# A change to a kernel

A Trainium2 kernel in Tile. Each change is traced through the code before it is run; then its result is given, and at the end why.

## The inputs

From the reference program:

~~~python
D_MODEL = 1024
BATCH = 1
SEQ = 512
DEPTH = 2
HEAD_DIM = 64
Q_BLOCK = 128
MIX_W = 512
N_BRANCH = 4
SWA_HEADS = 8
SWA_KV_HEADS = 2
SWA_WINDOW = 128
CONV_K = 3
NSA_HEADS = 8
NSA_KV_HEADS = 2
CMP_BLOCK = 32
CMP_STRIDE = 16
CMP_HIDDEN = 256
SEL_BLOCK = 64
SEL_TOPK = 16
NSA_WINDOW = 512
RET_HEADS = 4
RET_QK_DIM = 64
RET_V_DIM = 128
RET_CHUNK = 128
ROPE_BASE = 10000.0
D_FF = 2816
EPS = 1e-6
SWA_Q = SWA_HEADS * HEAD_DIM
SWA_KV = SWA_KV_HEADS * HEAD_DIM
NSA_Q = NSA_HEADS * HEAD_DIM
NSA_KV = NSA_KV_HEADS * HEAD_DIM
RET_QK = RET_HEADS * RET_QK_DIM
RET_V = RET_HEADS * RET_V_DIM
IN_WIDTHS = (
    SWA_Q, SWA_KV, SWA_KV,
    MIX_W, MIX_W, MIX_W,
    NSA_Q, NSA_KV, NSA_KV, NSA_KV, NSA_KV, NSA_KV, NSA_KV,
    NSA_HEADS * 3,
    RET_QK, RET_QK, RET_V, RET_V,
    N_BRANCH * D_MODEL,
)
IN_TOTAL = sum(IN_WIDTHS)
SPLIT_POINTS = tuple(int(v) for v in np.cumsum(IN_WIDTHS)[:-1])
kernel_name = "hybrid_parallel_gated_swa_conv_nsa_retention"
~~~

The reference program's inputs, by name, type and shape:

~~~text
x: float32 [1, 512, 1024]
ffn1_norm: float32 [2, 1024]
ffn1_w_gate: float32 [2, 1024, 2816]
ffn1_w_up: float32 [2, 1024, 2816]
ffn1_w_down: float32 [2, 2816, 1024]
mix_norm: float32 [2, 1024]
w_in: float32 [2, 1024, 9240]
merge_gate_bias: float32 [2, 4096]
swa_q_gain: float32 [2, 64]
swa_k_gain: float32 [2, 64]
swa_sinks: float32 [2, 8]
conv_w: float32 [2, 3, 1, 512]
nsa_q_gain: float32 [2, 64]
nsa_k_gain: float32 [2, 3, 64]
cmp_pos_k: float32 [2, 32, 64]
cmp_pos_v: float32 [2, 32, 64]
cmp_wk1: float32 [2, 2048, 256]
cmp_wk2: float32 [2, 256, 64]
cmp_wv1: float32 [2, 2048, 256]
cmp_wv2: float32 [2, 256, 64]
ret_norm_gain: float32 [2, 512]
w_branch: float32 [2, 4, 512, 1024]
w_out: float32 [2, 1024, 1024]
ffn2_norm: float32 [2, 1024]
ffn2_w_gate: float32 [2, 1024, 2816]
ffn2_w_up: float32 [2, 1024, 2816]
ffn2_w_down: float32 [2, 2816, 1024]
~~~

## The kernel

This version passes the check below. Parts that the changes do not touch are left out, as marked.

~~~python
import math
from contextlib import ExitStack
import numpy as np
import concourse.bass as bass
import concourse.tile as tile
from concourse import mybir
F32 = mybir.dt.float32
F32R = mybir.dt.float32r
I32 = mybir.dt.int32
AF = mybir.ActivationFunctionType
OP = mybir.AluOpType
AX = mybir.AxisListType
T = 512
D = 1024
NT = T // 128
KT = D // 128
# ... lines 17 to 28 left out
_CW = dict(ident=128, causal=512, band=256, cmpm=NT * 32, xi=RH, zeta=RH, decay=2, half=32, empty=NT,
           dmask=RH * 128, cos=NT * 32, sin=NT * 32)
_CM = sum(_CW[k] for k in ("causal", "band", "cmpm", "xi", "zeta", "decay", "half", "empty"))
def _consts():
# ... lines 33 to 48 left out
    half = 32
    inv = f(10000.0) ** (-np.arange(half, dtype=f) / f(half))
    ang = (np.arange(T, dtype=f)[:, None] * inv[None, :]).astype(f)
    for nm, v in (("cos", np.cos(ang)), ("sin", np.sin(ang))):
        c[nm] = v.reshape(NT, 128, half).transpose(1, 0, 2).reshape(128, -1)
# ... lines 54 to 58 left out
    c["half"] = np.pad(np.stack([p < 64, p >= 64], 1), ((0, 0), (0, 30)))
    return np.ascontiguousarray(np.concatenate([c[k].astype(f) for k in _CW], 1))
def body(tc, ins, out):
    nc = tc.nc
    pe, dve, act, pool, sp = nc.tensor, nc.vector, nc.scalar, nc.gpsimd, nc.sync
    L = ins["w_in"].shape[0]
    es = ExitStack()
    cp = es.enter_context(tc.tile_pool(name="cp", bufs=1))
    wp = es.enter_context(tc.tile_pool(name="wp", bufs=2))
    pp = es.enter_context(tc.tile_pool(name="pp", bufs=1, space=bass.MemoryType.PSUM))
    def mm_t():
        return pp.tile([128, 512], F32, name="mm", tag="mm", bufs=3)
    def sc_t():
        return pp.tile([128, 512], F32, name="sc", tag="sc", bufs=2)
    def tp_t():
        return pp.tile([128, 512], F32, name="tp", tag="tp", bufs=2)
    def pv_t():
        return pp.tile([128, 512], F32, name="pv", tag="pv", bufs=1)
    def fv(ap):
        return ap.bitcast(F32)
    ident = cp.tile([128, 128], F32, name="ident")
    act.dma_start(ident, ins["consts"][:, :128])
    C = {}
    ones = cp.tile([128, 128], F32, name="ones")
    dve.memset(ones, 1.0)
    xf = ins["x"].rearrange("b t d -> (b t) d")
# ... lines 85 to 99 stand in the diff
            v = fp.tile([128, 128], F32, name="z", tag="z", bufs=2)
            o0 = o = L * KT if names[0] == "mix_norm" else 0
            for nm in names:
                a = ins[nm]
                if nm == "conv_w":
                    a = a.rearrange("l k o (c p) -> (l k o c) p", p=128)
                elif nm.startswith("cmp"):
# ... lines 107 to 109 left out
                (act if first else sp).dma_start(v[o - o0:o - o0 + a.shape[0], :], a)
                VO[nm] = o
                o += a.shape[0]
            n = o - o0
            ps = tp_t()
            pe.transpose(ps[:, :n], v[:n, :], ident[:n, :n])
            dve.tensor_copy(vec[:, o0:o], ps[:, :n])
# ... lines 117 to 129 stand in the diff
            h = [small([128, NT], name="ssh", bufs=2) for _ in range(2)]
            for c in range(2):
                act.activation(junk, xin[c][:, i], AF.Square, accum_out=h[c][:, 0:1])
            dve.tensor_tensor(ss[:, i:i + 1], h[0][:, 0:1], h[1][:, 0:1], op=OP.add)
        norm_end(ss)
    def vcol(nm, i):
        v = vec1 if nm in ("ffn1_norm", "mix_norm", "ffn2_norm", "merge_gate_bias") else vec2
# ... lines 137 to 143 stand in the diff
        dve.tensor_scalar(i, i, -1, 0x5F3759DF, op0=OP.mult, op1=OP.add)
        hv = small([parts, n], F32, "rs_h", 2)
        dve.tensor_scalar(hv, v, -0.5, None, op0=OP.mult)
        y = i.bitcast(F32)
        for k in range(3):
            t = small([parts, n], F32, "rs_t", 2)
            dve.tensor_tensor(t, y, y, op=OP.mult)
            dve.tensor_tensor(t, t, hv, op=OP.mult)
            yn = small([parts, n], F32, f"rs_y{k}", 2)
            dve.scalar_tensor_tensor(yn, t, 1.5, y, op0=OP.add, op1=OP.mult)
            y = yn
        return y
    def raw_t():
        if ph.get("half") is not None:
            r, ph["half"] = ph["half"], None
            return r
        r = wp.tile([128, 4096], F32, name="raw", tag="raw", bufs=2)
        ph["half"] = r[:, 2048:]
        return r[:, :2048]
    def load_pair(wg, wu, p):
        ph["half"] = None
        raw = wp.tile([128, 4096], F32, name="raw", tag="raw", bufs=2).rearrange("p (w k n) -> p w k n", w=2, k=KT)
# ... lines 166 to 180 stand in the diff
    def load(src, k, n):
        raw = raw_t()[:, :k * n].rearrange("p (k n) -> p k n", k=k)
        sp.dma_start(raw, src.rearrange("(k p) n -> p k n", p=128))
        return raw
    def dot(ps, w, a, ks, first, last, n=0):
        whi, wlo = w
        ahi, alo = a
        passes = []
        for kw, ka in ks:
            passes += [(whi[:, kw], ahi[:, ka]), (whi[:, kw], alo[:, ka]), (wlo[:, kw], ahi[:, ka])]
        for j, (x, y) in enumerate(passes):
            pe.matmul(ps, x, y, start=first and j == 0, stop=last and j == len(passes) - 1)
    def weights_fm(src, col0, ntiles, k=KT):
        j = 0
        while j < ntiles:
            m = min(2, ntiles - j)
            raw = ph["raws"].pop(0) if ph["raws"] else load(src[:, col0 + j * 128:col0 + (j + m) * 128], k, m * 128)
            for s in range(m):
                yield split(raw[:, :, s * 128:(s + 1) * 128], (k, 128))
            j += m
    st, ph = {}, {}
    xd = es.enter_context(tc.tile_pool(name="xd", bufs=1, space=bass.MemoryType.DRAM))
    def enter(key, side):
        ph[key + "_cm"] = tc.tile_pool(name=key, bufs=1, side=side, reuse_waits="tile")
        ph[key] = ph[key + "_cm"].__enter__()
# ... lines 206 to 211 stand in the diff
        return cp.tile([128, 2048], F32R, name="E", tag="E", bufs=3)
    def new_norm(comb=False):
        shape = [128, 4, 4, 256] if comb else [128, KT, T]
        st["hi"] = cp.tile(shape, F32R, name="Ahi", tag="Ahi")
        st["lo"] = cp.tile(shape, F32R, name="Alo", tag="Alo")
        st["acc"] = ph["fp"].tile([128, T], F32, name="acc", tag="acc", bufs=1)
        st["order"], ph["sq"] = [], False
# ... lines 219 to 245 stand in the diff
    def factor(u, s, c):
        if u < 4:
            return st["lo" if s else "hi"][:, c, u]
        return st["e"][u - 4][:, s, c]
    def split_in(d, gain):
        XT = ph["XT"]
        act.activation(st["hi"][:, d], XT[:, d], AF.Copy, scale=gain)
        dve.scalar_tensor_tensor(st["lo"][:, d], XT[:, d], gain, fv(st["hi"][:, d]), op0=OP.mult, op1=OP.subtract)
    def norm_in(d, gain, comb=False):
        XT = ph["XT"]
        (comb_in if comb else split_in)(d, gain)
        if not ph["sq"]:
            ph["sq"] = True
            act.activation(st["acc"], XT[:, d], AF.Square)
# ... lines 260 to 266 stand in the diff
            for i in range(NT):
                pe.matmul(ss[:, i:i + 1], st["acc"][:, i * 128:(i + 1) * 128], ones[:, 0:1], start=True, stop=True)
        v = small([128, NT], name="nv", bufs=1)
        dve.tensor_scalar(v, ss, 1.0 / D, EPS, op0=OP.mult, op1=OP.add)
        y = rsqrt(v, NT)
        rc = small([128, NT], name="rc", bufs=1)
        dve.tensor_copy(rc, y)
        dg = ph["fp"].tile([128, T], F32, name="z", tag="z", bufs=2)
        for i in range(NT):
            dve.tensor_scalar(dg[:, i * 128:(i + 1) * 128], ident, rc[:, i:i + 1], None, op0=OP.mult)
        ps = tp_t()
        for i in range(NT):
            s = slice(i * 128, (i + 1) * 128)
            pe.matmul(ps[:, s], ones, dg[:, s], start=True, stop=True)
# ... lines 281 to 405 stand in the diff
        for k, w in list(_CW.items())[1:]:
            if o < _CM:
                C[k] = cst[:, o:o + w]
            o += w
        def p_t():
            return aq.tile([128, 512], F32, name="P", tag="P", bufs=9)
        gt = mp.tile([128, 264], F32, name="gt")
        gq = mp.tile([128, 512], F32, name="w2", tag="w2", bufs=6)
        G, o, oq = {}, 0, 0
        for nm, a in (("swa_q", ins["swa_q_gain"][l]), ("swa_k", ins["swa_k_gain"][l]),
                      ("nsa_q", ins["nsa_q_gain"][l]), ("nsa_k", ins["nsa_k_gain"][l].rearrange("a b -> (a b)")),
                      ("sink", ins["swa_sinks"][l])):
            n = a.shape[0]
# ... lines 419 to 424 left out
            sp.dma_start(G[nm], bass.AP(tensor=a.tensor, offset=a.offset, ap=[[0, 128], [1, n]]))
        dve.tensor_tensor(G["swa_k"], G["swa_k"], G["swa_q"], op=OP.mult)
        nk3 = G["nsa_k"].rearrange("p (a b) -> p a b", a=3)
        dve.tensor_tensor(nk3, nk3, G["nsa_q"][:, None, :].to_broadcast([128, 3, HD]), op=OP.mult)
        nsink = small([128, 8], name="nsink", bufs=1)
        dve.tensor_scalar(nsink, G["sink"], -1.0, None, op0=OP.mult)
        rck = small([128, NT], name="rck", bufs=1)
        dve.tensor_scalar(rck, rc, -0.125, None, op0=OP.mult)
        rkd = small([128, NT], name="rkd", bufs=1)
        dve.tensor_scalar(rkd, rc, 0.125, None, op0=OP.mult)
        r2 = small([128, NT], name="r2", bufs=1)
        dve.tensor_tensor(r2, rc, rc, op=OP.mult)
# ... lines 437 to 443 stand in the diff
            return aq.tile([128, 512], F32, name="ks", tag="ks", bufs=2)
        mark, pv_last = {}, [None]
# ... lines 446 to 452 stand in the diff
                ps = mm_t()
                dot(ps, w, A, ks, True, True)
                yield ps
        def proj_tm(col0, n, between=None):
            ps = [mm_t(), mm_t(), mm_t(), pv_t()]
            for k0 in range(0, KT, 4):
                raw = load(w_in[k0 * 128:(k0 + 4) * 128, col0:col0 + n], 4, n)
                for k1 in range(0, 4, 2):
                    whi, wlo = split(raw[:, k1:k1 + 2, :], (2, n))
                    for i in range(NT):
                        ts = slice(i * 128, (i + 1) * 128)
                        for k in range(2):
                            kk = k0 + k1 + k
                            p = [(A[0][:, kk, ts], whi[:, k]), (A[1][:, kk, ts], whi[:, k]), (A[0][:, kk, ts], wlo[:, k])]
                            for j, (a, w) in enumerate(p):
                                pe.matmul(ps[i][:, :n], a, w, start=kk == 0 and j == 0, stop=kk == KT - 1 and j == 2)
# ... lines 469 to 471 left out
        def conv():
            yh, yl = y_tiles()
            R2 = mp.tile([128, T], F32, name="th", tag="th", bufs=2)
            dve.tensor_tensor(R2, R, R, op=OP.mult)
            gx, gb_, gc = (proj_fm(o_, 4) for o_ in (O_BX, O_BB, O_BC))
            for j0 in (0, 2):
                zs, ys = [], []
                for j in (j0, j0 + 1):
                    z = w2()
                    dve.tensor_tensor(z, next(gx), R2, op=OP.mult)
                    zs.append(z)
                for j, z in zip((j0, j0 + 1), zs):
                    dve.tensor_tensor(z, next(gc), z, op=OP.mult)
                    y = w2()
                    act.activation(y, z, AF.Copy, scale=vcol("conv_w", (l * 3 + 2) * 4 + j))
                    for k in (1, 2):
                        dve.scalar_tensor_tensor(y[:, k:], z[:, :T - k], vcol("conv_w", (l * 3 + 2 - k) * 4 + j), y[:, k:], op0=OP.mult, op1=OP.add)
                    dve.tensor_tensor(y, y, R, op=OP.mult)
                    ys.append(y)
                for j, y in zip((j0, j0 + 1), ys):
                    dve.tensor_tensor(y, next(gb_), y, op=OP.mult)
                    act.activation(yh[:, j], y, AF.Copy)
                    dve.tensor_tensor(yl[:, j], y, fv(yh[:, j]), op=OP.subtract)
            return yh, yl
        def merge(b, y, perm, done=None):
            yh, yl = y
            wb = ins["w_branch"][l, b]
            gen = weights_fm(w_in, O_MG + b * D, KT)
            th = []
            def gate(d):
                ps = mm_t()
                dot(ps, next(gen), A, ks, True, True)
                z = mp.tile([128, T], F32, name="th", tag="th", bufs=2)
                dve.tensor_tensor(z, ps, R, op=OP.mult)
                act.activation(z, z, AF.Tanh, scale=0.5, bias=vcol("merge_gate_bias", (l * 4 + b) * KT + d))
                return z
            for c in range(2):
                raw = raw_t().rearrange("p (k n) -> p k n", k=4)
                cs = slice(c * 512, (c + 1) * 512)
                loaded = False
                for d in range(4 * c, 4 * c + 4):
                    z = gate(d)
                    if not loaded:
                        loaded = True
                        if perm:
                            for g in range(2):
                                sp.dma_start(raw[g * 64:(g + 1) * 64], wb[g * 256:(g + 1) * 256, cs].rearrange("(r d) n -> d r n", d=64))
                        else:
                            sp.dma_start(raw, wb[:, cs].rearrange("(k p) n -> p k n", p=128))
                    s = d - 4 * c
                    whi, wlo = split(raw[:, :, s * 128:(s + 1) * 128], (4, 128))
                    ps = mm_t()
                    for k in range(4):
                        for j, (x, v) in enumerate(((whi, yh), (whi, yl), (wlo, yh))):
                            pe.matmul(ps, x[:, k], v[:, k], start=k == 0 and j == 0, stop=k == 3 and j == 2)
                    if merge.first:
                        dve.scalar_tensor_tensor(merged[:, d], z, 1.0, ps, op0=OP.add, op1=OP.mult)
                    else:
                        dve.scalar_tensor_tensor(z, z, 1.0, ps, op0=OP.add, op1=OP.mult)
# ... lines 531 to 534 left out
        merge.first = True
# ... lines 536 to 540 left out
        def retention(ps_q, ps_k, ps_v, ps_g):
# ... lines 542 to 592 left out
            for i in range(NT):
# ... lines 594 to 617 left out
                for h in range(RH):
                    hs = slice(h * 128, (h + 1) * 128)
# ... lines 620 to 622 left out
                if i < NT - 1:
# ... lines 624 to 627 left out
                    for h in range(RH):
                        rows, c = slice((h % 2) * 64, (h % 2) * 64 + 64), h // 2
                        src = ps[rows, c * 128:(c + 1) * 128]
# ... lines 631 to 644 left out
                for h in range(RH):
                    hs = slice(h * 128, (h + 1) * 128)
# ... lines 647 to 653 left out
        def q_prep(col0, between=None):
            qT, sqs = [], []
            for c, ps in enumerate(proj_fm(col0, 4)):
                sq = w2()
# ... lines 658 to 660 left out
                for h in range(2):
                    src = ps[h * 64:(h + 1) * 64]
# ... lines 663 to 669 left out
                pe.matmul(ps[c * 32:(c + 1) * 32], C["half"], sqs[c], start=True, stop=True, tile_position=(0, c * 32))
            sq = w2()
# ... lines 672 to 684 left out
        def k_scale(src, y, gains, dst):
# ... lines 686 to 690 left out
            hi, lo = (dst[:, s].rearrange("p a (r d) -> p a r d", r=2) for s in range(2))
            act.activation(hi.bitcast(F32R), b, AF.Copy)
            dve.tensor_tensor(lo.bitcast(F32R), b, hi, op=OP.subtract)
        def kv_prep(pk, nt, gains):
# ... lines 695 to 699 left out
            for i in range(NT):
                src = pk[i][:, :256 * nt].rearrange("p (y w n) -> p y w n", y=nt, w=2)
# ... lines 702 to 704 left out
                sq = w2()[:, :128 * nt].rearrange("p (y n) -> p y n", y=nt)
# ... lines 706 to 730 left out
        def soft_g(g, i, qT, rr, kT, s0, n, mask, wts, sink):
            nm = small([128, 4], name="nm", bufs=4)
            dn = small([128, 4], name="dn", bufs=4)
            P = []
# ... lines 735 to 748 left out
            if wts is not None:
# ... lines 750 to 753 left out
        def pv_acc(pv, P, nblk, V, first, last):
            def turn(j):
                pts = []
                for g in range(2):
                    ps = tp_t()
                    for r in range(4):
                        pe.transpose(ps[:, r * 128:(r + 1) * 128], P[4 * g + r][:, j * 128:(j + 1) * 128], ident)
                    pt = aq.tile([128, 512], F32, name="PT", tag="PT", bufs=3)
                    act.activation(pt, ps, AF.Copy)
                    pts.append(pt)
                return pts
            pts = turn(0)
            for j in range(nblk):
                nxt = turn(j + 1) if j + 1 < nblk else None
                for g in range(2):
                    pv_last[0] = pe.matmul(pv[g * 64:(g + 1) * 64], V(g, j), pts[g], start=first and j == 0, stop=last and j == nblk - 1)
                pts = nxt
        def swa_prep():
            return q_prep(O_AQ) + kv_prep(proj_tm(O_AK, 256), 1, [G["swa_k"]])
        def swa(qT, rr, V, kT):
            y = y_tiles()
            for i in range(NT):
                s0, n = (max(i - 1, 0) * 128, 256 if i else 128)
                mask = C["band"] if i else C["band"][:, 128:]
                P = soft(i, qT, rr, kT[0], s0, n, mask, None, True)
                pv = pv_t()
# ... lines 780 to 784 left out
        def compress():
            pos = ("cmp_pos_k", "cmp_pos_v")
            w1 = (ins["cmp_wk1"][l], ins["cmp_wv1"][l])
            H = sc_t()
            Zs = []
            for a, ps in enumerate(proj_fm(O_KC, 2)):
                Zt = b4().rearrange("p (g t) -> p g t", g=2)
                for g in range(2):
                    s = slice(g * 64, g * 64 + 64)
                    dve.tensor_tensor(Zt[0:64, g, :], ps[s], R[s], op=OP.mult)
                    dve.tensor_tensor(Zt[64:128, g, 0:T - 1], ps[s, 1:T], R[s, 1:T], op=OP.mult)
                Z = b4().rearrange("p (m g n) -> p m g n", m=16, g=2)
                dve.memset(Z[:, :, :, 31:32], 0.0)
                for g in range(2):
                    src = bass.AP(tensor=Zt.tensor, offset=Zt[:, g, :].offset, ap=[Zt.ap[0], [2, 16], [16, 31]])
                    pe_ = vec2[:, VO[pos[a]] + l * 16:VO[pos[a]] + l * 16 + 16]
                    dve.tensor_tensor(Z[:, :, g, 0:31], src, pe_[:, :, None].to_broadcast([128, 16, 31]), op=OP.add)
                Zs.append(Z)
            yield None
            for a in range(2):
                for m0 in range(0, 16, 8):
                    raw = load(w1[a][m0 * 128:(m0 + 8) * 128, :], 8, 256)
                    for m in range(m0, m0 + 8):
                        par = m % 2
                        pe.matmul(H[par * 64:(par + 1) * 64, a * 256:(a + 1) * 256], Zs[a][:, m].rearrange("p g n -> p (g n)"), raw[:, m - m0], start=m < 2, stop=m >= 14)
                    yield None
            hh, t = w2()[:, :256], w2()[:, :256]
            for a in range(2):
                rows, cs = slice(a * 64, (a + 1) * 64), slice(a * 256, (a + 1) * 256)
                act.activation(hh[rows], H[64:128, cs], AF.Copy)
                dve.tensor_tensor(hh[rows], H[0:64, cs], hh[rows], op=OP.add)
            dve.tensor_tensor(t, hh, hh, op=OP.mult)
            dve.tensor_scalar(t, t, 0.044715, 1.0, op0=OP.mult, op1=OP.add)
            dve.tensor_tensor(t, t, hh, op=OP.mult)
            act.activation(t, t, AF.Tanh, scale=math.sqrt(2.0 / math.pi))
            dve.scalar_tensor_tensor(t, t, 1.0, hh, op0=OP.add, op1=OP.mult)
            ps = tp_t()
            for c in range(2):
# ... lines 823 to 829 stand in the diff
            for a in range(2):
                for c in range(2):
                    pe.matmul(ps[0:64, a * 64:(a + 1) * 64], hT[:, c, a * 64:(a + 1) * 64], w2t[:, a, c], start=c == 0, stop=c == 1)
            kc = w2()[0:64, 0:128]
            act.activation(kc, ps[0:64, 0:128], AF.Copy)
            vb = mp.tile([64, 128], F32, name="vb")
# ... lines 836 to 840 left out
            sq = w2()[0:64, 0:64]
            s1 = small([64, 1], name="kss1", bufs=1)
            act.activation(sq, kc[:, 0:64], AF.Square, accum_out=s1)
            dve.tensor_scalar(s1, s1, 1.0 / HD, EPS, op0=OP.mult, op1=OP.add)
            k_scale(kc[:, None, 0:64], rsqrt(s1, 1, 64), [nk3[:, 0]], stk)
            kcT = mp.tile([128, 2, 64], F32R, name="kcT")
            ps = tp_t()
            for s in range(2):
                pe.transpose(ps[:, s * 64:(s + 1) * 64], stk[:, s, 0], ident[:64, :64])
            act.activation(kcT.rearrange("p g (s n) -> p g s n", s=2), ps[:, 0:128].rearrange("p (s g n) -> p g s n", s=2, g=2), AF.Copy)
            yield kcT, vb
        def nsa(gates):
# ... lines 853 to 860 left out
            for i in range(NT):
                n = (i + 1) * 128
                pv = pv_t()
                ps = sc_t()
# ... lines 865 to 868 left out
                dve.tensor_tensor(x, sh[:, :, 1], cm[:, i, None, :].to_broadcast([128, 8, 32]), op=OP.add)
                dve.tensor_tensor(x, sh[:, :, 0], x, op=OP.add)
                dve.tensor_tensor(x, x, rr[:, i, :, None].to_broadcast([128, 8, 32]), op=OP.mult)
                nm = small([128, 8], name="cnm", bufs=2)
                dve.tensor_reduce(nm, x, axis=AX.X, op=OP.min)
                dve.tensor_scalar(nm, nm, C["empty"][:, i:i + 1], None, op0=OP.min)
                dve.tensor_tensor(x, x, nm[:, :, None].to_broadcast([128, 8, 32]), op=OP.subtract)
                xf_ = x.rearrange("p h n -> p (h n)")
                act.activation(xf_, xf_, AF.Exp, scale=-1.0)
                dn = small([128, 8], name="cdn", bufs=2)
                dve.tensor_reduce(dn, x, axis=AX.X, op=OP.add)
# ... lines 880 to 884 left out
                for g in range(2):
                    dve.tensor_tensor(pc[:, :, g], x[:, 4 * g:4 * g + 4], w[:, 4 * g:4 * g + 4, None].to_broadcast([128, 4, 32]), op=OP.mult)
                ps = tp_t()
                for r in range(4):
                    pe.transpose(ps[0:64, r * 128:(r + 1) * 128], pc[:, r].rearrange("p g n -> p (g n)"), ident)
                pt = aq.tile([128, 512], F32, name="PT", tag="PT", bufs=3)
                act.activation(pt[0:64], ps[0:64], AF.Copy)
                pe.matmul(pv, vb, pt[0:64], start=True, stop=False)
                mask = C["causal"][:, 512 - n:]
                for ty in range(2):
                    P = soft(i, qT, rr, kT[ty], 0, n, mask, g3[:, i, :, 1 + ty], False)
# ... lines 896 to 900 left out
        st["rch"] = rch
# ... lines 902 to 905 left out
        with tc.issue_after(mark["swa"].ins):
            yd, gates = retention(lambda: proj_tm(O_CG, 280), lambda: proj_tm(O_DK, 256), lambda: proj_tm(O_DV, 512), lambda: proj_tm(O_DG, 512))
        merge(0, ya, True)
        with tc.issue_after(mark["ret"].ins):
            yc = nsa(gates)
        leave("aq")
        merge(3, yd, False)
        m = [], []
        def out_in(d):
            if d % 2 == 0:
                for t in m:
                    t.append(b4().rearrange("p (k t) -> p k t", k=2).bitcast(F32R))
            hi, lo = (t[d // 2][:, d % 2] for t in m)
# ... lines 919 to 940 stand in the diff
            pe.transpose(ps[:, i * 128:(i + 1) * 128], ph["XT"][:, d, i * 128:(i + 1) * 128], ident)
        o_ = ph["fp"].tile([128, T], F32, name="z", tag="z", bufs=2)
# ... lines 943 to 974 stand in the diff
_INS = ["x", "ffn1_norm", "ffn1_w_gate", "ffn1_w_up", "ffn1_w_down", "mix_norm", "w_in", "merge_gate_bias",
        "swa_q_gain", "swa_k_gain", "swa_sinks", "conv_w", "nsa_q_gain", "nsa_k_gain", "cmp_pos_k", "cmp_pos_v",
        "cmp_wk1", "cmp_wk2", "cmp_wv1", "cmp_wv2", "ret_norm_gain", "w_branch", "w_out",
        "ffn2_norm", "ffn2_w_gate", "ffn2_w_up", "ffn2_w_down"]
def build(shapes):
    import concourse.bacc as bacc
    nc = bacc.Bacc("TRN2", target_bir_lowering=False, num_devices=1, dynamic_dma_scratch_size=1024)
    ins = {n: nc.dram_tensor(f"in_{n}_dram", s, F32, kind="ExternalInput").ap() for n, s in shapes.items()}
    out = nc.dram_tensor("out_0_dram", shapes["x"], F32, kind="ExternalOutput").ap()
    with tile.TileContext(nc) as tc:
        body(tc, ins, out)
    return nc
def kernel(**inputs):
# ... lines 988 to 990 left out
    nc = build({n: a.shape for n, a in arrays.items()})
    r = run_bass_kernel_spmd(nc, [{f"in_{n}_dram": a for n, a in arrays.items()}], core_ids=[0])
    return r.results[0]["out_0_dram"]
~~~

## The check

Each version is built for the chip and then run in the instruction-level simulator with its race detector on. The run must end, and the outputs must be finite and agree with the reference within bounds. A version can fail by a data race, a semaphore race, a deadlock, NaN or inf, wrong values, a read of memory that it has not written, or a refusal by the build. The simulator fills memory that was never written with NaN and refuses most reads of bytes that still belong to an earlier tile. Tile gives a tile its slot at its first write; tiles of one tag take their slots in the order in which the code first writes them, while other ready work may be reordered; a deadlock over slots is found when the kernel is built. The race detector takes semaphore waits and drains, with what follows from them, as order. Queue order serves between TensorE's matmuls and transposes, except in the row-tile case below; on another engine it does not order a compute instruction's write after an earlier compute instruction's read, whatever the distance. It also counts as data races, when nothing orders them, two engines on one PSUM bank and 32-partition quadrant, reads included; two matmuls from different row tiles of one tiling mode into one bank and quadrant; and two Pool instructions in which different Q7 cores both read or both write the same 16 partitions, the cores being counted from each operand's start partition. A wait on an engine's compute instruction covers its earlier compute instructions. Most reads of SBUF or PSUM bytes last written under another tensor's name are refused, padding included.

## Change 1, to the kernel above

~~~diff
--- before.py
+++ after.py
@@ -85,15 +85,13 @@
     VO = {}
     vec1 = cp.tile([128, 128], F32, name="vec1")
     vec2 = cp.tile([128, 128], F32, name="vec2")
-    def start():
+    def start(F):
         ph["raws"] = []
         fp = ph["fp"]
         xin = [ph["hp"].tile([128, 2048], F32, name="O", tag="O", bufs=2).rearrange("p (i d) -> p i d", i=NT) for _ in range(2)]
         for c in range(4):
             cs = slice((c % 2) * 256, (c % 2 + 1) * 256)
             sp.dma_start(xin[c // 2][:, :, cs], xf.rearrange("(i p) d -> p i d", p=128)[:, :, c * 256:(c + 1) * 256])
-            if c == 1:
-                ph["pair"] = load_pair(ins["ffn1_w_gate"][0], ins["ffn1_w_up"][0], 0)
         for names in ((vec1, "ffn1_norm"), (vec1, "mix_norm", "ffn2_norm", "merge_gate_bias"), (vec2, "conv_w", "cmp_pos_k", "cmp_pos_v")):
             vec, names = names[0], names[1:]
             first = names == ("ffn1_norm",)
@@ -117,13 +115,17 @@
         gb = VO["merge_gate_bias"]
         dve.tensor_scalar(vec1[:, gb:gb + L * 32], vec1[:, gb:gb + L * 32], 0.5, None, op0=OP.mult)
         XT = ph["XT"]
+        F.prep(3)
         new_norm(True)
         for d in range(KT):
             ps = mm_t()
             for i in range(NT):
                 pe.transpose(ps[:, i * 128:(i + 1) * 128], xin[d // 4][:, i, (d % 4) * 128:(d % 4 + 1) * 128], ident)
-            dve.tensor_copy(XT[:, d, :], ps)
-            comb_in(d, vcol("ffn1_norm", d))
+            comb_in(d, vcol("ffn1_norm", d), ps)
+            act.activation(XT[:, d, :], ps, AF.Copy)
+        return lambda: first_norm(xin)
+    def first_norm(xin):
+        fp = ph["fp"]
         ss = small([128, NT], name="ss", bufs=1)
         for i in range(NT):
             junk = fp.tile([128, T], F32, name="z", tag="z", bufs=2)
@@ -137,7 +139,7 @@
         return v[:, VO[nm] + i:VO[nm] + i + 1]
     def small(shape, dt=F32, name="sm", bufs=6):
         n = int(np.prod(shape[1:]))
-        return wp.tile([shape[0], n], dt, name=name, tag=name, bufs=bufs)
+        return (ph.get("mx") or wp).tile([shape[0], n], dt, name=name, tag=name, bufs=bufs)
     def rsqrt(v, n, parts=128):
         i = small([parts, n], I32, "rs_i", 2)
         dve.tensor_scalar(i, v.bitcast(I32), 1, None, op0=OP.logical_shift_right)
@@ -166,15 +168,15 @@
         for i, w in enumerate((wg, wu)):
             sp.dma_start(raw[:, i], w[:, p * 256:(p + 1) * 256].rearrange("(k p) n -> p k n", p=128))
         return raw
-    def split(src, shape):
+    def split(src, shape, hurry=True):
         n = shape[0] * shape[1]
         pool = wp
         if ph.get("two"):
             ph["flip"] = not ph.get("flip", False)
-            pool = ph["hp"] if ph["flip"] else wp
+            pool = ph["fp"] if ph["flip"] else wp
         hi = pool.tile([128, 1024], F32R, name="whi", tag="whi", bufs=2)[:, :n].rearrange("p (a b) -> p a b", a=shape[0])
         lo = pool.tile([128, 1024], F32R, name="wlo", tag="wlo", bufs=2)[:, :n].rearrange("p (a b) -> p a b", a=shape[0])
-        with tc.high_priority():
+        with tc.high_priority() if hurry else ExitStack():
             act.activation(hi, src, AF.Copy)
             dve.tensor_tensor(lo, src, fv(hi), op=OP.subtract)
         return hi, lo
@@ -206,6 +208,7 @@
         return ph[key]
     def leave(key):
         ph[key + "_cm"].__exit__(None, None, None)
+        ph[key] = None
     def open_x():
         ph["XT"] = enter("fp", "right").tile([128, KT, T], F32, name="XT")
     def e_t():
@@ -219,27 +222,29 @@
         if comb:
             st["e"] = [e_t().rearrange("p (s c t) -> p s c t", s=2, c=4) for _ in range(3)]
     def stage_t():
-        if "mx" in ph and ph["mx"] is not None:
-            return ph["mx"].tile([128, 2048], F32R, name="y0", tag="y0").bitcast(F32)
+        if ph.get("mb") is not None:
+            return ph["mb"].tile([128, 2048], F32R, name="y0", tag="y0").bitcast(F32)
         return ph["hp"].tile([128, 2048], F32, name="O", tag="O", bufs=2)
-    def comb_in(d, gain):
-        XT, c = ph["XT"], d // 2
+    def comb_in(d, gain, src=None):
+        c = d // 2
         if c not in st["order"]:
             st["order"].append(c)
             st["cf"] = stage_t().rearrange("p (u t) -> p u t", u=8)
         F = st["cf"]
-        x = XT[:, d].rearrange("p (h t) -> p h t", h=2)
+        x = (ph["XT"][:, d] if src is None else src).rearrange("p (h t) -> p h t", h=2)
         if d % 2 == 0:
             act.activation(F[:, 0:8:7], x, AF.Copy, scale=gain)
             return
         act.activation(F[:, 1:6:4], x, AF.Copy, scale=gain)
+        hi, lo, e = st["hi"][:, c], st["lo"][:, c], st["e"]
+        act.activation(hi[:, 0:2], F[:, 0:2], AF.Copy)
         dve.tensor_tensor(F[:, 4], F[:, 5], F[:, 7], op=OP.subtract)
         dve.scalar_tensor_tensor(F[:, 2], F[:, 4], -1.0, F[:, 0], op0=OP.mult, op1=OP.subtract)
+        dve.tensor_tensor(lo[:, 0:2], F[:, 0:2], fv(hi[:, 0:2]), op=OP.subtract)
         dve.tensor_tensor(F[:, 3], F[:, 0], F[:, 7], op=OP.subtract)
+        act.activation(hi[:, 2:4], F[:, 2:4], AF.Copy)
         dve.scalar_tensor_tensor(F[:, 6], F[:, 2], -1.0, F[:, 1], op0=OP.mult, op1=OP.subtract)
-        hi, lo, e = st["hi"][:, c], st["lo"][:, c], st["e"]
-        act.activation(hi, F[:, 0:4], AF.Copy)
-        dve.tensor_tensor(lo, F[:, 0:4], fv(hi), op=OP.subtract)
+        dve.tensor_tensor(lo[:, 2:4], F[:, 2:4], fv(hi[:, 2:4]), op=OP.subtract)
         for u in range(3):
             act.activation(e[u][:, 0, c], F[:, 4 + u], AF.Copy)
             dve.tensor_tensor(e[u][:, 1, c], F[:, 4 + u], fv(e[u][:, 0, c]), op=OP.subtract)
@@ -260,7 +265,7 @@
         else:
             sq = ph["fp"].tile([128, T], F32, name="z", tag="z", bufs=2)
             act.activation(sq, XT[:, d], AF.Square)
-            dve.tensor_tensor(st["acc"], st["acc"], sq, op=OP.add)
+            pool.tensor_tensor(st["acc"], st["acc"], sq, op=OP.add)
     def norm_end(ss=None):
         if ss is None:
             ss = tp_t()[:, :NT]
@@ -281,125 +286,169 @@
         R = cp.tile([128, T], F32, name="R", tag="R")
         act.activation(R, ps, AF.Copy)
         st["R"], st["rc"] = R, rc
-    def ffn(wg, wu, wd, done):
-        R, fp, hp, XT = st["R"], ph["fp"], ph["hp"], ph["XT"]
+    AHEAD = 3
+    class Line:
+        def __init__(self):
+            self.items, self.ready, self.got = [], 0, []
+        def add(self, prep, run):
+            self.items.append((prep, run))
+        def prep(self, n):
+            while self.ready < min(n, len(self.items)):
+                self.got.append(self.items[self.ready][0]())
+                self.ready += 1
+        def go(self, nxt=None):
+            n = len(self.items)
+            for i in range(n):
+                self.prep(i + 1 + AHEAD)
+                if nxt and i + 1 + AHEAD > n:
+                    nxt.prep(i + 1 + AHEAD - n)
+                self.items[i][1](self.got[i])
+                self.got[i] = None
+    def ffn(wg, wu, wd, norm, done):
         NP = FT // 2
-        ph["two"] = True
-        order = st["order"]
-        def h_t():
-            return hp.tile([128, 2, 2, T], F32R, name="h", tag="h", bufs=3)
+        main, tail = Line(), Line()
+        raws, hs, rawds = {}, {}, {}
         def s_t():
-            return hp.tile([128, 1024], F32, name="s", tag="s", bufs=3).rearrange("p (a b) -> p a b", a=8)
+            return ph["fp"].tile([128, 1024], F32, name="s", tag="s", bufs=3).rearrange("p (a b) -> p a b", a=8)
         def snap(ps, name):
-            t = hp.tile([128, T], F32, name=name, tag=name, bufs=1)
+            t = ph["hp"].tile([128, T], F32, name=name, tag=name, bufs=1)
             act.activation(t, ps, AF.Copy)
             return t
+        def half(t):
+            return t.rearrange("p (w t) -> p w t", w=2)
+        def blocks(p):
+            if p not in raws:
+                raws[p] = load_pair(wg, wu, p)
+            v = raws[p].rearrange("p w (c b) (a n) -> p (w c) b a n", b=2, a=2)
+            return [[v[:, :, b, a] for b in range(2)] for a in range(2)]
         def product(ps, w, u, first, last):
             whi, wlo = w
             n = 0
-            for c in order:
+            for c in st["order"]:
                 for x, s in ((whi, 0), (whi, 1), (wlo, 0)):
                     for g in range(2):
                         pe.matmul(ps[:, g * 256:(g + 1) * 256], x[:, g * 4 + c], factor(u, s, c), start=first and n == 0,
                                   stop=last and n >= 22, skip_group_check=True)
                         n += 1
-        hs = []
-        def down_load(f0, nf, d0):
-            n = 2048 // nf
-            raw = hp.tile([128, 2048], F32, name="rawd", tag="rawd").rearrange("p (k n) -> p k n", k=nf)
-            sp.dma_start(raw, wd[f0 * 128:(f0 + nf) * 128, d0 * 128:d0 * 128 + n].rearrange("(k p) n -> p k n", p=128))
+        def sum_t(a, b):
+            t = s_t()
+            dve.tensor_tensor(t, a, b, op=OP.add)
+            return t
+        def step(p):
+            v = {}
+            def unit(src):
+                return split(src, (8, 128), False)
+            def p1():
+                v["X"] = blocks(p)
+                return unit(v["X"][0][0])
+            def p2():
+                if p + 1 < NP:
+                    blocks(p + 1)
+                return unit(v["X"][0][1])
+            def p6():
+                v["s1"] = sum_t(v["X"][1][0], v["X"][1][1])
+                v["s2"] = sum_t(v["s1"], v["X"][0][0])
+                return unit(v["s2"])
+            def p7():
+                return unit(sum_t(v["X"][0][0], v["X"][1][0]))
+            def p3():
+                return unit(sum_t(v["s2"], v["X"][0][1]))
+            def p4():
+                return unit(v["X"][1][1])
+            def r1(w):
+                v["x"] = sc_t()
+                product(v["x"], w, 0, True, False)
+                v["sn1"] = snap(v["x"], "sn1")
+            def r2(w):
+                py = pv_t()
+                product(py, w, 1, True, True)
+                v["O"] = ph["hp"].tile([128, 2048], F32, name="O", tag="O", bufs=2).rearrange("p (w f h t) -> p w f h t", w=2, f=2, h=2)
+                dve.tensor_tensor(v["O"][:, :, 0, 0], half(py), half(v["sn1"]), op=OP.add)
+                if p == 0:
+                    norm()
+            def r6(w):
+                product(v["x"], w, 2, False, False)
+                v["U"] = snap(v["x"], "sn2")
+            def r5(w):
+                v["z"] = tp_t()
+                product(v["z"], w, 3, True, False)
+                v["Z"] = snap(v["z"], "sn3")
+            def r7(w):
+                product(v["x"], w, 4, False, False)
+                dve.scalar_tensor_tensor(v["O"][:, :, 1, 1], half(v["x"]), -1.0, half(v["Z"]), op0=OP.mult, op1=OP.subtract)
+            def r3(w):
+                product(v["z"], w, 5, False, True)
+                dve.tensor_tensor(v["O"][:, :, 0, 1], half(v["z"]), half(v["U"]), op=OP.add)
+            def r4(w):
+                O = v["O"]
+                product(v["x"], w, 6, False, True)
+                act.activation(O[:, :, 1, 0], half(v["x"]), AF.Copy, scale=-1.0)
+                og, ou = (O[:, w].rearrange("p f h t -> p f (h t)") for w in range(2))
+                rb = st["R"][:, None, :].to_broadcast([128, 2, T])
+                dve.tensor_tensor(og, og, rb, op=OP.mult)
+                act.activation(og, og, AF.Silu)
+                dve.tensor_tensor(ou, ou, rb, op=OP.mult)
+                dve.tensor_tensor(ou, ou, og, op=OP.mult)
+                h = ph["hp"].tile([128, 2, 2, T], F32R, name="h", tag="h", bufs=4)
+                hs[p] = h
+                act.activation(h[:, 0], ou, AF.Copy)
+                dve.tensor_tensor(h[:, 1], ou, fv(h[:, 0]), op=OP.subtract)
+            a, b = down_at.get(p, ([], []))
+            main.add(p1, r1)
+            main.add(p2, r2)
+            main.add(p6, r6)
+            for q in a:
+                main.add(*q)
+            main.add(lambda: unit(v["s1"]), r5)
+            main.add(p7, r7)
+            for q in b:
+                main.add(*q)
+            main.add(p3, r3)
+            main.add(p4, r4)
+        def down_load(f0, nf, d0, nd):
+            raw = ph["hp"].tile([128, 2048], F32, name="rawd", tag="rawd")[:, :nf * nd * 128].rearrange("p (k n) -> p k n", k=nf)
+            sp.dma_start(raw, wd[f0 * 128:(f0 + nf) * 128, d0 * 128:(d0 + nd) * 128].rearrange("(k p) n -> p k n", p=128))
             return raw
-        def down_mm(ps, w, j, f0, nf, first, last):
-            whi, wlo = w
-            for k in range(nf):
-                h = hs[(f0 + k) // 2]
-                b = (f0 + k) % 2
-                for n, (x, s) in enumerate(((whi, 0), (whi, 1), (wlo, 0))):
-                    pe.matmul(ps, x[:, k, j * 128:(j + 1) * 128], h[:, s, b], start=first and k == 0 and n == 0, stop=last and k == nf - 1 and n == 2)
-        def add(d, ps):
-            dve.scalar_tensor_tensor(XT[:, d], ps, 0.5, XT[:, d], op0=OP.mult, op1=OP.add)
-        def down_unit(raw, q, f0, d0):
-            w = split(raw[:, :, q * 256:(q + 1) * 256], (4, 256))
-            for j in range(2):
-                ps = mm_t()
-                down_mm(ps, w, j, f0, 4, True, True)
-                add(d0 + 2 * q + j, ps)
+        def down_unit(f0, nf, d0, nd, l0, ln, end):
+            def prep():
+                key = (f0, l0)
+                if key not in rawds:
+                    rawds[key] = down_load(f0, nf, l0, ln)
+                return split(rawds[key][:, :, (d0 - l0) * 128:(d0 - l0 + nd) * 128], (nf, nd * 128), False)
+            def run(w):
+                whi, wlo = w
+                for j in range(nd):
+                    ps = mm_t()
+                    for k in range(nf):
+                        h, b = hs[(f0 + k) // 2], (f0 + k) % 2
+                        for n, (x, s) in enumerate(((whi, 0), (whi, 1), (wlo, 0))):
+                            pe.matmul(ps, x[:, k, j * 128:(j + 1) * 128], h[:, s, b], start=k == 0 and n == 0, stop=k == nf - 1 and n == 2)
+                    XT = ph["XT"]
+                    dve.scalar_tensor_tensor(XT[:, d0 + j], ps, 0.5, XT[:, d0 + j], op0=OP.mult, op1=OP.add)
+                    if end:
+                        done(d0 + j)
+            return prep, run
+        down_at = {}
+        for p0 in (0, 2):
+            for k in range(2):
+                down_at[p0 + 2 + k] = tuple([down_unit(2 * p0, 4, 4 * k + 2 * q, 2, 4 * k, 4, False)] for q in range(2))
+        for k in range(2):
+            down_at[7 + k] = tuple([down_unit(8, 6, 4 * k + 2 * q + j, 1, 4 * k + 2 * q, 2, False) for j in range(2)] for q in range(2))
         for p in range(NP):
-            raw = ph.pop("pair") if "pair" in ph else load_pair(wg, wu, p)
-            v = raw.rearrange("p w (c b) (a n) -> p (w c) b a n", b=2, a=2)
-            X = [[v[:, :, b, a] for b in range(2)] for a in range(2)]
-            f0, d0 = 4 * (p // 2 - 1), 4 * (p % 2)
-            if p >= 2:
-                rawd = down_load(f0, 4, d0)
-            def add_w(a, b):
-                t = s_t()
-                with tc.high_priority():
-                    dve.tensor_tensor(t, a, b, op=OP.add)
-                return t
-            px = sc_t()
-            product(px, split(X[0][0], (8, 128)), 0, True, False)
-            s1 = snap(px, "sn1")
-            py = pv_t()
-            product(py, split(X[0][1], (8, 128)), 1, True, True)
-            O = hp.tile([128, 2048], F32, name="O", tag="O", bufs=2).rearrange("p (w f h t) -> p w f h t", w=2, f=2, h=2)
-            def half(t):
-                return t.rearrange("p (w t) -> p w t", w=2)
-            dve.tensor_tensor(O[:, :, 0, 0], half(py), half(s1), op=OP.add)
-            w1 = add_w(X[1][0], X[1][1])
-            w2_ = add_w(w1, X[0][0])
-            product(px, split(w2_, (8, 128)), 2, False, False)
-            U = snap(px, "sn2")
-            if p >= 2:
-                down_unit(rawd, 0, f0, d0)
-            pz = tp_t()
-            product(pz, split(w1, (8, 128)), 3, True, False)
-            Z = snap(pz, "sn3")
-            w3 = add_w(X[0][0], X[1][0])
-            product(px, split(w3, (8, 128)), 4, False, False)
-            dve.scalar_tensor_tensor(O[:, :, 1, 1], half(px), -1.0, half(Z), op0=OP.mult, op1=OP.subtract)
-            if p >= 2:
-                down_unit(rawd, 1, f0, d0)
-            w4 = add_w(w2_, X[0][1])
-            product(pz, split(w4, (8, 128)), 5, False, True)
-            dve.tensor_tensor(O[:, :, 0, 1], half(pz), half(U), op=OP.add)
-            product(px, split(X[1][1], (8, 128)), 6, False, True)
-            act.activation(O[:, :, 1, 0], half(px), AF.Copy, scale=-1.0)
-            og, ou = (O[:, w].rearrange("p f h t -> p f (h t)") for w in range(2))
-            rb = R[:, None, :].to_broadcast([128, 2, T])
-            dve.tensor_tensor(og, og, rb, op=OP.mult)
-            act.activation(og, og, AF.Silu)
-            dve.tensor_tensor(ou, ou, rb, op=OP.mult)
-            dve.tensor_tensor(ou, ou, og, op=OP.mult)
-            h = h_t()
-            hs.append(h)
-            act.activation(h[:, 0], ou, AF.Copy)
-            dve.tensor_tensor(h[:, 1], ou, fv(h[:, 0]), op=OP.subtract)
-        f0 = 4 * (NP // 2 - 1)
-        rawd = down_load(f0, 4, 4)
-        ws = [split(rawd[:, :, q * 256:(q + 1) * 256], (4, 256)) for q in range(2)]
-        rawd = down_load(f0 + 4, 2, 0)
-        for q in range(2):
-            ps = [mm_t(), mm_t()]
-            for j in range(2):
-                down_mm(ps[j], ws[q], j, f0, 4, True, False)
-            if q == 0:
-                w = split(rawd[:, :, 512:1024], (2, 512))
-            for j in range(2):
-                down_mm(ps[j], w, 2 * q + j, f0 + 4, 2, False, True)
-                add(4 + 2 * q + j, ps[j])
-                done(4 + 2 * q + j)
-        w = split(rawd[:, :, 0:512], (2, 512))
-        for d in range(4):
-            ps = mm_t()
-            down_mm(ps, w, d, f0 + 4, 2, True, True)
-            add(d, ps)
-            done(d)
-        ph["two"] = False
-    def mixer(l, spill):
+            step(p)
+        for d in range(KT):
+            tail.add(*down_unit(14, 8, d, 1, d // 2 * 2, 2, True))
+        return main, tail
+    def ffn_run(F, nxt=None):
+        ph["two"] = True
+        main, tail = F
+        main.go(tail)
+        tail.go(nxt[0] if nxt else None)
+    def mixer(l, spill, F):
         A, R, rc = (st["hi"], st["lo"]), st["R"], st["rc"]
         w_in = ins["w_in"][l]
         ks = [(k, k) for k in range(KT)]
-        mp, aq = enter("mx", "left"), enter("aq", "right")
+        mb, mp, aq = enter("mb", "left"), enter("mx", "left"), enter("aq", "right")
         cst = mp.tile([128, _CM], F32, name="cst")
         sp.dma_start(cst, ins["consts"][:, 128:128 + _CM])
         o = 0
@@ -437,7 +486,7 @@
         dve.tensor_scalar(r2, r2, 1.0 / HD, None, op0=OP.mult)
         merged = mp.tile([128, KT, T], F32, name="merged")
         def b4():
-            return mp.tile([128, 1024], F32, name="b4", tag="b4", bufs=9)
+            return mb.tile([128, 1024], F32, name="b4", tag="b4", bufs=9)
         def w2():
             return mp.tile([128, 512], F32, name="w2", tag="w2", bufs=6)
         def ks_t():
@@ -446,7 +495,7 @@
         ny = [0]
         def y_tiles():
             ny[0] += 1
-            y = (e_t(), e_t() if ny[0] % 2 else mp.tile([128, 2048], F32R, name="y0", tag="y0"))
+            y = (e_t(), e_t() if ny[0] % 2 else mb.tile([128, 2048], F32R, name="y0", tag="y0"))
             return tuple(t.rearrange("p (k t) -> p k t", k=4) for t in y)
         def proj_fm(col0, ntiles):
             for w in weights_fm(w_in, col0, ntiles):
@@ -823,7 +872,7 @@
                 pe.transpose(ps[:, c * 128:(c + 1) * 128], t[:, c * 128:(c + 1) * 128], ident)
             hT = w2()[:, :256].rearrange("p (c n) -> p c n", c=2)
             act.activation(hT.rearrange("p c n -> p (c n)"), ps[:, :256], AF.Copy, scale=0.5)
-            w2t = mp.tile([128, 2, 2, 64], F32, name="cw2")
+            w2t = p_t()[:, :256].rearrange("p (a c d) -> p a c d", a=2, c=2)
             for a, nm in enumerate(("cmp_wk2", "cmp_wv2")):
                 sp.dma_start(w2t[:, a], ins[nm][l].rearrange("(c p) d -> p c d", p=128))
             ps = tp_t()
@@ -919,22 +968,33 @@
             act.activation(hi, merged[:, d], AF.Copy)
             dve.tensor_tensor(lo, merged[:, d], fv(hi), op=OP.subtract)
         merge(2, yc, True, out_in)
+        leave("mx")
         open_x()
         XT = ph["XT"]
         for d in range(KT):
             sp.dma_start(XT[:, d], spill[:, d])
+        ph["two"] = True
         new_norm(True)
-        for d, (whi, wlo) in enumerate(weights_fm(ins["w_out"][l], 0, KT)):
-            ps = mm_t()
-            for k in range(KT):
-                hi, lo = (t[k // 2][:, k % 2] for t in m)
-                for j, (x, v) in enumerate(((whi, hi), (whi, lo), (wlo, hi))):
-                    pe.matmul(ps, x[:, k], v, start=k == 0 and j == 0, stop=k == KT - 1 and j == 2)
-            dve.scalar_tensor_tensor(XT[:, d], ps, 0.5, XT[:, d], op0=OP.mult, op1=OP.add)
-            norm_in(d, vcol("ffn2_norm", l * KT + d), True)
-        norm_end()
-        leave("mx")
-        ph["mx"] = None
+        line, raws = Line(), {}
+        def out_unit(d):
+            def prep():
+                if d // 2 not in raws:
+                    raws[d // 2] = load(ins["w_out"][l][:, d // 2 * 256:(d // 2 + 1) * 256], KT, 256)
+                return split(raws[d // 2][:, :, d % 2 * 128:(d % 2 + 1) * 128], (KT, 128), d < 4)
+            def run(w):
+                whi, wlo = w
+                ps = mm_t()
+                for k in range(KT):
+                    hi, lo = (t[k // 2][:, k % 2] for t in m)
+                    for j, (x, v) in enumerate(((whi, hi), (whi, lo), (wlo, hi))):
+                        pe.matmul(ps, x[:, k], v, start=k == 0 and j == 0, stop=k == KT - 1 and j == 2)
+                dve.scalar_tensor_tensor(XT[:, d], ps, 0.5, XT[:, d], op0=OP.mult, op1=OP.add)
+                norm_in(d, vcol("ffn2_norm", l * KT + d), True)
+            return prep, run
+        for d in range(KT):
+            line.add(*out_unit(d))
+        line.go(F[0])
+        leave("mb")
     def flush(d):
         ps = mm_t()
         for i in range(NT):
@@ -943,32 +1003,43 @@
         act.activation(o_, ps, AF.Copy)
         of = out.rearrange("b (i p) d -> p (b i) d", p=128)
         act.dma_start(of[:, :, d * 128:(d + 1) * 128], o_.rearrange("p (i d) -> p i d", i=NT))
+    spills = [xd.tile([128, KT, T], F32, name="xs", tag=f"xs{l}") for l in range(L)]
+    def to_mix(l):
+        def done(d):
+            sp.dma_start(spills[l][:, d], ph["XT"][:, d])
+            if d == 0:
+                new_norm()
+            norm_in(d, vcol("mix_norm", l * KT + d))
+        return done
+    def to_next(l):
+        def done(d):
+            if l == L - 1:
+                flush(d)
+                return
+            if d == 0:
+                new_norm(True)
+            norm_in(d, vcol("ffn1_norm", (l + 1) * KT + d), True)
+        return done
+    def weights(n, l):
+        return (ins[f"ffn{n}_w_{k}"][l] for k in ("gate", "up", "down"))
     open_x()
     enter("hp", "left")
-    start()
+    first = []
+    F = ffn(*weights(1, 0), lambda: first[0](), to_mix(0))
+    ph["two"] = True
+    first.append(start(F[0]))
     for l in range(L):
-        spill = xd.tile([128, KT, T], F32, name="xs", tag=f"xs{l}")
-        def to_mix(d, l=l):
-            sp.dma_start(spill[:, d], ph["XT"][:, d])
-            if d == 4:
-                new_norm()
-            norm_in(d, vcol("mix_norm", l * KT + d))
-        ffn(ins["ffn1_w_gate"][l], ins["ffn1_w_up"][l], ins["ffn1_w_down"][l], to_mix)
+        ffn_run(F)
+        ph["two"] = False
         norm_end()
         leave("hp")
         leave("fp")
-        mixer(l, spill)
+        F = ffn(*weights(2, l), norm_end, to_next(l))
+        mixer(l, spills[l], F)
         enter("hp", "left")
-        def to_next(d, l=l):
-            if l == L - 1:
-                flush(d)
-                return
-            if d == 4:
-                new_norm(True)
-            norm_in(d, vcol("ffn1_norm", (l + 1) * KT + d), True)
-        ffn(ins["ffn2_w_gate"][l], ins["ffn2_w_up"][l], ins["ffn2_w_down"][l], to_next)
-        if l < L - 1:
-            norm_end()
+        nxt = ffn(*weights(1, l + 1), norm_end, to_mix(l + 1)) if l < L - 1 else None
+        ffn_run(F, nxt)
+        F = nxt
     leave("hp")
     leave("fp")
     es.close()
~~~

### Trace

1. Hunks in order.
 - `start(F)`: `load_pair` call removed, `F.prep(3)` added; `comb_in` now gets the PSUM tile `ps` (tag `mm`); the `XT` copy moves to ScalarE behind it. The squares over `xin` move to `first_norm`.
 - `small`: takes pool `mx` while that is open, else `wp`.
 - `split`: `whi`/`wlo` alternate between `fp` and `wp`; `hurry` flag.
 - `leave` sets the key to None; `stage_t` uses `mb` `y0`, else `hp` tag `O`, bufs=2.
 - `comb_in`: optional `src`; hi/lo halves split.
 - `norm_in`: the sum into `acc` moves to Pool.
 - `ffn`: `Line` with AHEAD=3, `h` bufs=4, `s` in `fp`, new down units.
 - mixer: pool `mb` below `mx` holds `b4` and `y0`; `w2t` becomes a `P` slot of `aq`; `mx` left before `open_x`; output projection as a `Line`.
 - Driver: spills up front, `to_mix`/`to_next` use d == 0, `first` holds the late norm.

2. `start`, tag `O`. `xin = [ph["hp"].tile([128, 2048], F32, name="O", tag="O", bufs=2)... for _ in range(2)]` takes both slots. `xin[0]` holds columns 0 to 511 (d = 0..3), `xin[1]` those of d = 4..7. Readers are the transposes `xin[d // 4][:, i, ...]` and the squares in `first_norm`. `open_x()` and `enter("hp", "left")` run first and `mb` is not open, so `stage_t` returns a third `O` tile. Its first write, at d = 0, is `act.activation(F[:, 0:8:7], x, AF.Copy, scale=gain)`. That write needs `xin[0]` or `xin[1]` released.

3. Can that slot come free? The older code also read `xin` for squares later in the text than the first staging write, so that alone is no cycle: squares need only `xin` and `z` slots and can be moved ahead. In it, `mm` tiles were emptied by `dve.tensor_copy(XT[:, d, :], ps)`, which needs no `O` slot, so all eight groups of transposes could run with staging still waiting.

4. Now the `mm` readers. For each d the tile `ps` is read by `comb_in(d, vcol("ffn1_norm", d), ps)`, with `x = (ph["XT"][:, d] if src is None else src)`, and by the `XT` activation. `mm_t` has bufs=3, and `F.prep(3)` allocates no `mm` tile. d = 0, 1, 2 take slots 0, 1, 2. d = 3 is the fourth `mm` tile and needs one of these three released.
 - Slot of d = 0: its reader writes `F[:, 0:8:7]` of the third `O` tile.
 - Slot of d = 1: its reader writes `F[:, 1:6:4]` of the same tile.
 - Slot of d = 2: its reader writes the fourth `O` tile (c = 1), first written after the third.
 Every one waits for an `O` slot.

5. Close the loop. Third `O` tile waits for a release of `xin[0]`, which includes the transposes of d = 3 from `xin[0][:, i, 384:512]`. These wait for an `mm` slot, which waits for the staging read of d = 0, 1 or 2, which waits for the third `O` tile. Does `xin[1]` offer an exit? Its readers are d = 4..7, whose `mm` tiles come after that of d = 3 in the tag. No exit. Reordering squares ahead does not help, since the transposes of d = 3 are themselves readers of `xin[0]`. The cycle holds on every schedule.

6. `F.prep(3)`: p1 loads pair 0, p2 loads pair 1, p6 makes `s1`, `s2`. Two `raw` slots, three of four hi/lo slots, two of three `s` slots. Closes at `F.prep(3)`.

7. `Line` slots. Before `run(i)` units up to i+3 are prepared: four live, against two in `fp` and two in `wp`. Unit 4 replaces unit 0 after `run(0)` has been written. Closes. At i = 5 of the output line, `F[0].prep(1)` loads a pair into the slot of a `raw` tile whose splits are all written; it touches only `wp` and `fp`, not the absent `hp`.

8. `h` with bufs=4 and NP = 11. Down units at steps 2, 3 use h 0, 1; steps 4, 5 use 2, 3; steps 7, 8 use 4, 5, 6; the tail uses 7..10. `h[8]` takes `h[4]`'s slot in `r4` of step 8, after its last down unit in the text. Widths: 4*4*128 = 2048, 6*2*128 = 1536, 8*2*128 = 2048, all within `rawd`. Closes.

9. Space in the feed-forward phase, bytes per partition. `cp`: 2048 + 32768 + 24576 + 2048 = 61440. `wp`: 32768 + 16384 + 17*32 = 49696. `fp`: 16384 + 2048 + 4096 + 16384 + 12288 = 51200. `hp`: 16384 + 32768 + 6144 + 8192 = 63488. Sum 225824. The Trainium skill gives 224 KiB active, 229376; with the scratch of `dynamic_dma_scratch_size=1024` taken off, about 228,200 are left. It fits by about 2,400. The default 16 KiB reserve is no counterargument: the older total of about 220,600 would already exceed about 212,800.

10. `w2t = p_t()[:, :256]`: two DMAs fill all 256 columns, the matmuls read them with no `yield` between, and nine `P` slots against eight live ones leave one. Closes. `pool.tensor_tensor` on `acc` and `sq`: both SBUF, so Pool may read them.

11. `leave("mx")` follows `merge(2, yc, True, out_in)`, whose `m` tiles are `b4` in `mb`, still open; `small` then falls back to `wp` since `leave` stored None. Closes.

12. Weighing: the one fault found is the cycle of step 5, over two `O` slots and three `mm` slots at the kernel's start. It depends on no timing, and a slot deadlock is found when the kernel is built, before any value is computed. The forecast is a deadlock.

Verdict before the run: it deadlocks (chance of passing: 5 in 100).

### Result

The version deadlocked.

~~~text
DeadlockException: Deadlock detected!
Tile O_140 (needed by I-141, InstActivation from kernel.py::236) is waiting for a slot of tag 'O' (without tag= or offset=, a tile's tag is its name) of pool 'hp' (bufs=2); all of that tag's slots are held by O_81, O_82.
Tile mm_172 (needed by I-173, InstMatmult from kernel.py::123) is waiting for a slot of tag 'mm' (without tag= or offset=, a tile's tag is its name) of pool 'pp' (bufs=3); all of that tag's slots are held by mm_135, mm_143, mm_164.
Tile raw_468 (needed by I-469, InstDMACopy from kernel.py::169) is waiting for a slot of tag 'raw' (without tag= or offset=, a tile's tag is its name) of pool 'wp' (bufs=2); all of that tag's slots are held by raw_107, raw_114.
Tile whi_284 (needed by I-286, InstActivation from kernel.py::180) is waiting for a slot of tag 'whi' (without tag= or offset=, a tile's tag is its name) of pool 'fp' (bufs=2); all of that tag's slots are held by whi_110, whi_125.
Tile rawd_1062 (needed by I-1063, InstDMACopy from kernel.py::410) is waiting for a slot of tag 'rawd' (without tag= or offset=, a tile's tag is its name) of pool 'hp' (bufs=1); all of that tag's slots are held by rawd_768.
Tile whi_378 (needed by I-380, InstActivation from kernel.py::180) is waiting for a slot of tag 'whi' (without tag= or offset=, a tile's tag is its name) of pool 'wp' (bufs=2); all of that tag's slots are held by whi_117, whi_251.
Tile s_502 (needed by I-503, InstTensorTensor from kernel.py::335) is waiting for a slot of tag 's' (without tag= or offset=, a tile's tag is its name) of pool 'fp' (bufs=3); all of that tag's slots are held by s_282, s_376, s_500.
If the tiles on a line above must be live at the same time, raise bufs= for their tag or give some of them another tag.
  line 1062, in kernel: nc = build({n: a.shape for n, a in arrays.items()})
  line 1055, in build: with tile.TileContext(nc) as tc:
~~~

## Trying a fix

Step 5 found this cycle. O_81 and O_82 are the two xin tiles, O_140 is the first staging tile, and mm_135, mm_143 and mm_164 belong to d = 0, 1, 2. mm_172 is that of d = 3, whose transposes must still read xin[0]. The staging needs slots outside tag O.

~~~diff
--- before.py
+++ after.py
@@ -222,5 +222,7 @@
         if comb:
             st["e"] = [e_t().rearrange("p (s c t) -> p s c t", s=2, c=4) for _ in range(3)]
-    def stage_t():
+    def stage_t(first=False):
+        if first:
+            return ph["hp"].tile([128, 2048], F32R, name="h", tag="h", bufs=4).bitcast(F32)
         if ph.get("mb") is not None:
             return ph["mb"].tile([128, 2048], F32R, name="y0", tag="y0").bitcast(F32)
@@ -230,5 +232,5 @@
         if c not in st["order"]:
             st["order"].append(c)
-            st["cf"] = stage_t().rearrange("p (u t) -> p u t", u=8)
+            st["cf"] = stage_t(src is not None).rearrange("p (u t) -> p u t", u=8)
         F = st["cf"]
         x = (ph["XT"][:, d] if src is None else src).rearrange("p (h t) -> p h t", h=2)
~~~

The four staging tiles of the start fill the four h slots, which stand empty until r4 of step 0, so every mm tile can be drained. Each has 8192 bytes, the size of h, and the total stays 225824. The O tile of step 0 waits for the squares of first_norm, which need no product and can move ahead. Later stagings keep their tags. The risk is a second fault in the long rewrite. Chance of passing: 76 in 100.

The patched version passed the check.

The run confirms that staging outside tag `O` ends the deadlock and that the rest passes the check; the patched version was not run on a chip. The patch cures the fault and keeps the staging reads from PSUM. It gives up the free `h` slots at the start: the first four `h` tiles wait until the staging tiles have been read.

## Why change 1 failed

A tile gets its slot at its first write, in code order within a tag. That rule comes from the check. A reader that must write a staging tile therefore holds its PSUM slot until the staging has one. Before the change `dve.tensor_copy(XT[:, d, :], ps)` freed each `mm` tile without an `O` slot, so all transposes could run while the staging waited.

On a chip. The build stops while the instructions are being ordered, so no program exists and nothing reaches a chip.

The trace in hindsight. The forecast was right and by the true cause; step 5 decided it. Step 3 is false in "squares need only `xin` and `z` slots": they also take `ssh` tiles (bufs=2) and `ss`. The cycle does not rest on that. The pool sum in step 9 recounts to 225824 bytes; its 1024-byte scratch deduction was a reading of the argument name. Step 10's eight live `P` tiles rest partly on left-out lines. The message names the slot cycle; that the patched version passes with the rest unchanged supports steps 6 to 11 as far as the check goes.

To carry over. When a change makes a PSUM tile's reader write into a staging tile, check whether that staging tag's slots are held by the source that later PSUM fills still read, and count both tags' slots until the first possible release.
